# A change to a kernel

A Trainium2 kernel in raw Bass. Each change is traced through the code before it is run; then its result is given, and at the end why.

## The inputs

From the reference program:

~~~python
D_MODEL = 1024
BATCH = 1
SEQ = 1024
DEPTH = 2
N_MIXERS = 2
HEAD_DIM_A = 64
DIL_GROUPS = ((128, 1), (512, 4), (2048, 16))
HEADS_PER_GROUP_A = 6
N_HEADS_A = HEADS_PER_GROUP_A * len(DIL_GROUPS)
WIDTH_A = N_HEADS_A * HEAD_DIM_A
N_BUCKETS = 32
T5_MAX_DISTANCE = 1024
N_HEADS_B = 16
QK_NOPE_DIM = 64
QK_ROPE_DIM = 32
V_HEAD_DIM = 64
Q_LORA_RANK = 256
KV_LORA_RANK = 128
WIDTH_B = N_HEADS_B * V_HEAD_DIM
IN_B = Q_LORA_RANK + KV_LORA_RANK + QK_ROPE_DIM + WIDTH_B
ROPE_THETA = 10000.0
Q_BLOCK = 128
DEPTH_A = (DEPTH + N_MIXERS - 1) // N_MIXERS
DEPTH_B = DEPTH // N_MIXERS
DEEPNORM_ALPHA = (2.0 * DEPTH) ** 0.25
DEEPNORM_BETA = (8.0 * DEPTH) ** -0.25
LN_EPS = 1e-5
RMS_EPS = 1e-6
NEG_INF = -1e30
DA_HEADS = 4
DA_QK_DIM = 64
DA_V_DIM = 2 * DA_QK_DIM
DA_ROT_DIM = DA_QK_DIM // 4
ROPE_THETA_2 = 500000.0
RET_HEADS = 4
RET_QK_DIM = 32
RET_V_DIM = 2 * RET_QK_DIM
RET_THETA = 10000.0
RET_CHUNK = 128
POOL_GROUPS = 4
POOL_DIM = 64
IN_WIDTH = 2560
D_FF = 2816
def setup_inputs(seed=0):
    out = dict(first_inputs(seed))
    for name, value in second_inputs(seed + 1).items():
        if name != "x":
            out[name + "_2"] = value
    return out
def setup_inputs(seed=0):
    import zlib
    import numpy as np
    out = dict(_drawn_inputs(seed))
    spreads = {}
    factors = {'rel_bias': 8.0, 'ada_b': 8.0, 'b_q_norm': 8.0, 'b_w_uq': 7.866, 'b_kv_norm': 8.0}
    for name, (base, spread) in spreads.items():
        noise = np.random.default_rng([zlib.crc32(name.encode()), seed]).standard_normal(out[name].shape)
        drawn = base * np.exp(spread * noise) if base else spread * noise
        out[name] = __import__('jax').numpy.asarray(drawn.astype(out[name].dtype))
    for name, factor in factors.items():
        out[name] = (out[name] * factor).astype(out[name].dtype)
    return out
~~~

## The kernel

This version passes the check below. Parts that the changes do not touch are left out, as marked.

~~~python
import math
from contextlib import ExitStack
import numpy as np
import concourse.bass as bass
from concourse import mybir
F32 = mybir.dt.float32
F32R = mybir.dt.float32r
BF16 = mybir.dt.bfloat16
ALU = mybir.AluOpType
ACT = mybir.ActivationFunctionType
AXX = mybir.AxisListType.X
ALPHA = 4.0 ** 0.25
NS = 11
# ... lines 14 to 71 left out
class Signals:
    def __init__(self):
        self.sems, self.n, self.value, self.emitting = {}, {}, {}, False
        self.program, self.of = None, {}
    def up(self, name, key=None, by=1):
        assert self.of.setdefault(name, self.program) == self.program, (name, self.of[name], self.program)
        self.n[name] = self.n.get(name, 0) + by
        self.value[name, key] = self.n[name]
        return self.sems.get(name), by
    def also(self, name, key):
        self.value[name, key] = self.n[name]
    def at(self, name, key=None):
        return (name, self.value[name, key]) if self.emitting else (name, self.value.get((name, key), 0))
    def last(self, name):
        return name, self.n.get(name, 0)
class Nothing:
    def then_inc(self, sem, by):
        return self
class Queue:
    def __init__(self, sig, eng=None):
        self.sig, self.e, self.passed, self.none = sig, eng, {}, Nothing()
    def wait_ge(self, name, value):
        if self.passed.get(name, 0) < value:
            self.passed[name] = value
            if self.e is not None:
                self.e.wait_ge(self.sig.sems[name], value)
# ... lines 98 to 101 left out
    def activation(self, *a, **k):
        return self.none if self.e is None else self.e.activation(*a, **k)
    def tensor_copy(self, *a):
        return self.none if self.e is None else self.e.tensor_copy(*a)
    def tensor_tensor(self, *a):
        return self.none if self.e is None else self.e.tensor_tensor(*a)
    def tensor_scalar(self, *a):
        return self.none if self.e is None else self.e.tensor_scalar(*a)
    def stt(self, out, a, s, b, o1, o2, **k):
        if self.e is None:
            return self.none
        return self.e.scalar_tensor_tensor(out=out, in0=a, scalar=s, in1=b, op0=o1, op1=o2, **k)
# ... lines 114 to 117 left out
    def reciprocal(self, *a):
        return self.none if self.e is None else self.e.reciprocal(*a)
# ... lines 120 to 125 left out
    def dma_start(self, *a):
        return self.none if self.e is None else self.e.dma_start(*a)
class Banks:
# ... lines 129 to 135 stand in the diff
        self.begin()
    def begin(self):
        self.next, self.holds, self.before = {}, {}, {}
    def take(self, key, ring):
        r = self.RINGS[ring]
        n = self.next.get(ring, 0)
        self.next[ring] = n + 1
        b = r[n % len(r)]
        self.before[key] = [self.holds[x] for x in b if x in self.holds]
        for x in b:
            self.holds[x] = key
        self.bank[key] = b[0]
        return b[0]
    def freed(self, key):
        return [self.sig.at(self.owner.get(k, "evac_a"), k) for k in self.before[key]]
    def of(self, key):
        return self.bank[key]
    def free(self, key, sem):
        self.owner[key] = sem
        return self.sig.up(sem, key)
    def done(self, key):
        return self.sig.at(self.owner.get(key, "evac_a"), key)
class Region:
    def __init__(self, k, off, end, tag):
        self.k, self.off, self.end, self.tag = k, off, end, tag
    def new(self, name, shape, dt=F32):
        t = self.k.place(f"{self.tag}_{name}", shape, dt, self.off)
        size = int(np.prod(shape[1:])) * (2 if dt == BF16 else 4)
        self.off += (size + 31) // 32 * 32
        assert self.off <= self.end, (self.tag, name, self.off - self.end)
        return t
def blk(j):
    return slice(j * 128, j * 128 + 128)
# ... lines 169 to 192 left out
class Kernel:
    def __init__(self, nc, I, out):
        self.nc, self.I, self.out = nc, I, out
        self.S = Signals()
        self.B = Banks(self.S)
# ... lines 198 to 202 left out
    def layout(self):
        nc = self.nc
        off = (nc.sbuf_base + 31) // 32 * 32
        thi = off
        self.end = nc.sbuf_usable_end // 32 * 32
        self.thi = self.place("thi", [128, 9, 1024], F32R, off)
        self.tfi = self.place("tfi", [128, 9, 1024], F32, off)
        off += 36864
        self.tlo = self.place("tlo", [128, 9, 1024], F32R, off)
        self.tfl = self.place("tfl", [128, 9, 1024], F32, off)
# ... lines 213 to 221 left out
        self.ones = c.new("ones", [128, 128])
# ... lines 223 to 240 left out
        gen = off
        v = Region(self, mod + 4096, mod + 16384, "tp")
        self.ohs, self.mk = v.new("oh", [32, 3, 512]), v.new("mk", [6, 3, 512])
# ... lines 244 to 250 stand in the diff
        self.av, self.asg = r.new("v", [128, 5, 384]), r.new("sg", [128, 2, 384])
        self.agh = self.place("da_gh", [128, 8, 384], F32R, mod + 4096)
        agst = self.place("da_gs", [128, 8, 384], F32, r.off)
# ... lines 254 to 258 left out
        self.abias = r.new("bias", [128, 6, 320])
        last = Region(self, small, r.off, "da2")
        self.abias2 = last.new("bias", [128, 6, 128])
        self.yb = [r.new(f"y{i}", [128, 396]) for i in range(2)] + [last.new("y2", [128, 396])]
# ... lines 263 to 285 left out
        last = t.new("e3", [128, 1024])
# ... lines 287 to 294 left out
        self.qh, self.ql = [self.thi[:, 2 * i, :] for i in range(2)], [self.thi[:, 2 * i + 1, :] for i in range(2)]
        self.bp = [self.tfi[:, 4 + i, :] for i in range(3)] + [last[:]]
        def four(x):
            return x.rearrange("p (a b) -> p a b", a=4)
        self.bv = [[x[:, 4 * hf:4 * hf + 4, :] for hf in range(2)] for x in v] + [[four(self.thi[:, 7, half(hf)]) for hf in range(2)]]
# ... lines 300 to 327 left out
        self.it = [here.new(f"it{i}", [128, 512]) for i in range(2)]
# ... lines 329 to 332 left out
        hi, lo = self.w_off, self.w_off + NS * 2048
# ... lines 334 to 378 left out
    def build(self):
        with ExitStack() as ctx:
            self.ps = ctx.enter_context(self.nc.psum_tensor("ps", [128, 8, 512], F32))
# ... lines 382 to 393 left out
            def _(e):
# ... lines 395 to 397 left out
            def _(e):
# ... lines 399 to 401 left out
            def _(e):
# ... lines 403 to 405 left out
            def _(e):
# ... lines 407 to 409 left out
            def _(e):
# ... lines 411 to 415 left out
        self.S.program = program
# ... lines 417 to 496 left out
    def split(self, pool, key):
# ... lines 498 to 501 left out
        pool.tensor_tensor(self.wlo[:, s, 0:w], self.wst[:, s, 0:w], self.whi[:, s, 0:w],
                           ALU.subtract).then_inc(*self.S.up("w_lo", key))
    def pe_tiles(self, pe, st, nk, items, nb, ring, terms, wkey, ready, kready=None, after=None, amid=None):
        S, B = self.S, self.B
        sizes = nb if isinstance(nb, tuple) else (nb,) * -(-len(items) // nb)
        for g, size in enumerate(sizes):
# ... lines 508 to 512 left out
            for k in range(nk):
# ... lines 514 to 516 left out
                for it in group:
# ... lines 518 to 520 left out
                    if kready is not None:
                        pe.wait_ge(*kready(k, it))
                    if k == 0:
                        for event in B.freed((st, it)):
                            pe.wait_ge(*event)
                        for event in ready(it):
# ... lines 527 to 529 left out
                    if k == nk - 1:
                        ins.then_inc(*S.up("tile", (st, it)))
                        if end and it == group[-1]:
                            S.also("tile", ("w", key))
                    elif end and it == group[-1]:
# ... lines 535 to 537 left out
    def nat(self, w, cols, act=None, out=None):
        hi, lo = act or (self.thi, self.tlo)
        def terms(it, k, s, b):
            h, l = hi[:, k, cols(it)], lo[:, k, cols(it)]
            return self.ps[:, b, 0:w], ((h, self.whi[:, s, 0:w]), (h, self.wlo[:, s, 0:w]), (l, self.whi[:, s, 0:w]))
        return terms
    def transposed(self):
        def terms(it, k, s, b):
            c, r = blk(it[0]), half(it[1])
            return self.ps[:, b, :], ((self.whi[:, s, c], self.thi[:, k, r]), (self.whi[:, s, c], self.tlo[:, k, r]),
                                      (self.wlo[:, s, c], self.thi[:, k, r]))
        return terms
    def pe_turn(self, pe, key, blocks, ring, ready):
        b = self.B.take(key, ring)
        for event in self.B.freed(key):
            pe.wait_ge(*event)
        for event in ready:
            pe.wait_ge(*event)
        for i, x in enumerate(blocks):
            k, m = x.shape[0], x.shape[-1]
            ins = pe.transpose(self.ps[0:m, b, i * 128:i * 128 + k], x, self.ident[0:k, 0:k])
        ins.then_inc(*self.S.up("turned", key))
    def act_hi(self, act, key, kt, n, j, after=()):
# ... lines 561 to 564 left out
        act.activation(self.thi[:, kt:kt + n, blk(j)], src, ACT.Copy).then_inc(*self.S.up("hi", key))
    def dve_lo(self, dve, key, kt, n, j):
        dve.wait_ge(*self.S.at("hi", key))
        src = self.ps[:, self.B.of(key), 0:128 * n].rearrange("p (a b) -> p a b", a=n)
        dve.tensor_tensor(self.tlo[:, kt:kt + n, blk(j)], src, self.thi[:, kt:kt + n, blk(j)].bitcast(F32),
                          ALU.subtract).then_inc(*self.B.free(key, "evac_v"))
    def T_ready(self, st, j):
        return self.B.done(("T", st, j, 1))
    def pe_start(self, q):
# ... lines 574 to 590 stand in the diff
            for i in range(4):
                ins = q.matmul(self.ps[:, b, i:i + 1], self.amb[:, which, blk(i)], self.ones[:, 0:1], start=True, stop=True)
            ins.then_inc(*S.up("turned", col))
    def act_start(self, q):
        S, I = self.S, self.I
        q.dma_start(self.ident[:], I["k_ident"]).then_inc(*S.up("ld_ident", None, 16))
        q.dma_start(self.lamt[:], I["c"].rearrange("o (p k) -> p (o k)", k=8)).then_inc(*S.up("ld_c", None, 16))
        q.wait_ge(*S.at("ld_c"))
        q.activation(self.cc[:, 0:8], self.lamt[:], ACT.Silu).then_inc(*S.up("silu"))
# ... lines 600 to 620 stand in the diff
            q.wait_ge(*self.S.at("turned", key))
            q.activation(self.xT[:, 4 * h:4 * h + 4, blk(j)],
                         self.ps[:, self.B.of(key), :].rearrange("p (a b) -> p a b", a=4), ACT.Copy).then_inc(
                *self.B.free(key, "evac_a"))
    def dve_start(self, q):
        S, B, ps = self.S, self.B, self.ps
        q.memset(self.ones[:], 1.0).then_inc(*S.up("set", "ones"))
        q.memset(self.epst[:, 0:1], 1e-5).then_inc(*S.up("set", "eps5"))
# ... lines 629 to 656 stand in the diff
            q.tensor_scalar(acc, w, c, None, ALU.mult).then_inc(*S.up("m_use", key))
# ... lines 658 to 668 stand in the diff
    def m_four(self, h, which, i):
        t = (self.tfl if which else self.tfi)[:, 4 * h + 2 * i:4 * h + 2 * i + 2, :]
        return t.rearrange("p a (k n) -> p (a k) n", k=2)
    def pe_gate_sum(self, q, h):
        S, B = self.S, self.B
        key = ("gsum", h)
        b = B.take(key, "a3")
# ... lines 676 to 678 left out
        q.matmul(self.ps[:, b, :], self.ones[:], self.gate[0][:, half(h)], start=True, stop=True).then_inc(*S.up("tile", key))
    def dve_gate_sum(self, q, h):
        key = ("gsum", h)
        q.wait_ge(*self.S.at("tile", key))
        q.tensor_copy(self.gate[0][:, half(h)], self.ps[:, self.B.of(key), :]).then_inc(*self.B.free(key, "evac_v"))
    def sp_dilated(self, sp):
        win, src = self.I["a_w_in"][0], self.I["ada_w"][0].rearrange("(p k) n -> p k n", k=8)
        for h in range(2):
            for which in range(2):
                n = which * 1024 + h * 512
                for i in range(2):
                    sem = f"ld_s{4 * h + 2 * which + i}"
                    sp.dma_start(self.m_four(h, which, i), src[:, 4 * i:4 * i + 4, n:n + 512]).then_inc(
                        *self.S.up(sem, ("ada0", h, which, 4 * i), 16))
                    for k in range(4 * i, 4 * i + 4):
                        self.S.also(sem, ("ada0", h, which, k))
# ... lines 695 to 697 left out
        for g in range(3):
# ... lines 699 to 702 left out
            sp.wait_ge(*(self.S.at("tile", (("ag", g - 1), 7)) if g else self.S.at("lo", ("x", 7))))
# ... lines 704 to 709 left out
    def a_columns(self, n, g, k):
        c0 = n * 1152 + g * 384
        return self.I["a_w_in"][0][blk(k), c0:c0 + 384]
    def sp_second(self, sp, g):
        S, I = self.S, self.I
        if g == 0:
            sp.wait_ge(*S.at("turned", ("col", 1, 1)))
# ... lines 717 to 739 left out
    def pe_second(self, q, n):
        S, B = self.S, self.B
        if n < 0:
            return self.pe_gate_sum(q, n + 2)
        b = B.take(("ar", n), "a3")
# ... lines 745 to 747 left out
        q.matmul(self.ps[0:1, b, :], self.ones[:, 0:1], self.am, start=True, stop=True).then_inc(*S.up("tile", ("ar", n)))
    def dve_second_weigh(self, q, x):
        S, n, k = self.S, x // 8 - 2, x % 8
# ... lines 751 to 757 left out
    def dve_second(self, q, n):
        S, B = self.S, self.B
# ... lines 760 to 764 left out
        q.stt(row, self.ps[0:1, B.of(("ar", n)), :], 1.0 if n // 2 == 1 else 0.0, row, ALU.add, ALU.add).then_inc(
            *B.free(("ar", n), "evac_v"))
    def pool_dilated(self, q):
        S = self.S
        for g in range(3):
# ... lines 770 to 774 left out
            for k in range(8):
                q.tensor_copy(self.agh[:, k, :], self.agst[k]).then_inc(*S.up("gw_hi", (g, k)))
                q.wait_ge(*S.at("gw_hi", (g, k)))
                q.tensor_tensor(self.agl[k], self.agst[k], self.agh[:, k, :], ALU.subtract).then_inc(*S.up("gw_lo", (g, k)))
    def pe_dilated(self, q, g):
        S, B, ps = self.S, self.B, self.ps
        ready = lambda it: [S.at("lo", ("x", 7))]
        def made(it, k, s, b):
            c, r, p = blk(it[0]), half(it[1]), plane(max(g - 1, 0), k)
            return ps[:, b, :], ((self.whi[:, s, c], self.thi[:, p, r]), (self.whi[:, s, c], self.tlo[:, p, r]),
# ... lines 785 to 791 stand in the diff
                for event in B.freed(("tb", n)):
                    q.wait_ge(*event)
                q.matmul(ps[0:6, b, :], self.rb[:, n * 6:n * 6 + 6], self.ohs[:, n, :], start=True,
# ... lines 795 to 798 left out
        for t in range(2):
            B.take((("av", g), t), "proj")
# ... lines 801 to 806 left out
        for i in range(48 + 4):
            for u in (i, i + 1) if i < 48 and i % 2 == 0 else ():
                j, h = u // 6, u % 6
                k0, w, _, _ = geometry(g, j)
                p = slice(64 * (h % 2), 64 * (h % 2) + 64)
                key = ("as", g, u)
                b = B.take(key, "s3")
# ... lines 814 to 819 left out
            if 2 <= i < 50:
                u = i - 2
                key = ("at", g, u)
                b = B.take(key, "t3")
# ... lines 824 to 826 left out
                for n, (c, w, _) in enumerate(geometry(g, u // 6)[3]):
                    ins = q.transpose(ps[0:w, b, blk(n)], self.sb[u % 3][:, c:c + w], self.ident[:])
                ins.then_inc(*S.up("turned", key))
            if 3 <= i < 51:
# ... lines 831 to 833 left out
                if h == 0:
                    B.take(key, "o3")
# ... lines 836 to 857 left out
    def dense_steps(self, g, i):
        j, u = i // 6, i % 6
        t = j + 2
        steps = [("v", t, k) for k in range(8) if t < self.v_tiles(g)] + [("g", j, k) for k in range(8)]
# ... lines 862 to 868 left out
    TURNS = ((0, 4), (4, 4), (8, 1))
    def pe_y_turn(self, q, j, n, ring):
        c0, m = self.TURNS[n]
        self.pe_turn(q, ("T", "y", j, n), [(self.y01[:, c // 3, blk(c % 3)] if c < 6 else self.yb[j % 3][:, blk(c - 6)])
                                           for c in range(c0, c0 + m)], ring, [self.S.at("y_scaled", j)])
    def pe_eighth(self, q, key, g, k, rows, whi, wlo):
# ... lines 875 to 878 left out
        hi, lo = self.thi[:, plane(g, k), rows], self.tlo[:, plane(g, k), rows]
        q.matmul(out, hi, whi, start=(k == 0), stop=False)
        q.matmul(out, hi, wlo, start=False, stop=False)
        return q.matmul(out, lo, whi, start=False, stop=(k == 7))
    def pe_values(self, q, g, t, k):
        S = self.S
# ... lines 885 to 895 left out
        S = self.S
# ... lines 897 to 924 left out
    def act_dilated(self, q, g):
        S, B, ps = self.S, self.B, self.ps
# ... lines 927 to 929 left out
        else:
            q.wait_ge(*S.at("lo", ("x", 7)))
        for it in items_T(3, 4):
            key = (("aq", g), it)
            q.wait_ge(*S.at("tile", key))
            q.activation(*self.scatter_T(self.aq, g, *it, B.of(key)), ACT.Copy).then_inc(*B.free(key, "evac_a"))
        for k in range(8) if g else ():
# ... lines 937 to 939 left out
            q.activation(*self.sorted_plane(self.thi, g, k), ACT.Copy).then_inc(*S.up("perm_hi", (g, k)))
# ... lines 941 to 955 left out
        for i in range(48 + 4):
            if i < 48:
# ... lines 958 to 961 left out
                q.activation(s, s, ACT.Exp, scale=-1.0, bias=y[:, h:h + 1],
# ... lines 963 to 967 left out
            if i < 48 and i % 6 == 5:
                j = i // 6
                key = (("ag", g), j)
                q.wait_ge(*S.at("tile", key))
                if j >= 2:
# ... lines 973 to 979 stand in the diff
                j = (i - 3) // 6
                if g == 0:
                    dst = self.d_y[blk(j), g, :]
# ... lines 983 to 991 left out
        key = (("av", g), t)
# ... lines 993 to 996 left out
    def copy_pt(self, q, g, u):
        S, B, ps = self.S, self.B, self.ps
        key = ("at", g, u)
        b = B.of(key)
        sem = "evac_v" if u % 2 else "evac_a"
        rows = [w for _, w, _ in geometry(g, u // 6)[3]]
# ... lines 1003 to 1013 left out
    def dve_dilated(self, q, g):
        S, B, ps = self.S, self.B, self.ps
        if g == 0:
            q.wait_ge(*S.at("ld_tb"))
            for n in range(3):
                q.wait_ge(*S.at("tile", ("tb", n)))
                q.stt(self.mk[:, n, :], ps[0:6, B.of(("tb", n)), :], 8.0, self.mk[:, n, :], ALU.mult,
                      ALU.add).then_inc(*B.free(("tb", n), "evac_v"))
        else:
            q.wait_ge(*S.at("pv", ("a", g - 1, 47)))
        for n, it in enumerate(items_T(3, 4)):
            for k in range(8) if g and n == 4 else ():
# ... lines 1026 to 1028 left out
                q.tensor_copy(*self.sorted_plane(self.tlo, g, k)).then_inc(*S.up("perm_lo", (g, k)))
            key = (("ak", g), it)
            q.wait_ge(*S.at("tile", key))
            q.tensor_copy(*self.scatter_T(self.ak, g, *it, B.of(key))).then_inc(*B.free(key, "evac_v"))
        n = (256, 320, 128)[g]
        for i in range(48 + 4):
            if i < 48:
                j, h = i // 6, i % 6
                _, w, c0, _ = geometry(g, j)
                key = ("as", g, i)
                e1 = n - c0 - w
                bv = (self.abias2 if g == 2 else self.abias)[:, h, n - 1 - c0:e1 - 1 if e1 else None:-1]
# ... lines 1041 to 1052 left out
                q.tensor_tensor_reduce(self.sb[i % 3][:, 0:w], ps[:, B.of(key), 0:w], bv, -0.125, 3.0e38, ALU.add, ALU.min,
                                       self.row_stats(g, j)[:, h:h + 1]).then_inc(*B.free(key, "evac_v"))
# ... lines 1055 to 1058 left out
            if g < 2 and i < 48 and 1 <= i % 6 <= 4:
                self.dve_second_weigh(q, self.second_at(g, i))
            if i > 0 and i % 6 == 0:
# ... lines 1062 to 1072 stand in the diff
                q.wait_ge(*S.at("pv", ("a", g, i - 3)))
                q.wait_ge(*B.done((("ag", g), j)))
                y = self.yb[j % 3 if g == 2 else j % 2]
                if g == 2:
                    if j >= 3:
# ... lines 1078 to 1084 stand in the diff
    def act_y_load(self, q, j):
        if j:
            q.wait_ge(*self.S.at("turned", ("T", "y", j - 1, 1)))
# ... lines 1088 to 1092 left out
    def act_combine(self, q, i):
        S = self.S
        j = (i - 7) // 6
        if (i - 7) % 6 == 0 and 0 <= j < 8:
            e = self.weights(j)[0]
            q.wait_ge(*S.at("y_less", j))
            q.activation(e, e, ACT.Exp).then_inc(*S.up("y_exp", j))
# ... lines 1100 to 1105 left out
    def dve_combine(self, q, i):
        S = self.S
        def tt(o, a, b, op, key=None):
            q.tensor_tensor(o, a, b, op).then_inc(*S.up("v_seq", key))
            q.wait_ge(*S.last("v_seq"))
# ... lines 1111 to 1115 left out
        if (i - 7) % 6 == 0 and 0 <= j < 8:
            e, _, m = self.weights(j)
# ... lines 1118 to 1123 left out
            q.tensor_tensor(e, wide(m), sa[:, :, 0:6], ALU.subtract).then_inc(*S.up("y_less", j))
        j = (i - 8) // 6
        if (i - 8) % 6 == 0 and 0 <= j < 8:
# ... lines 1127 to 1130 left out
            tt(m, t[:, 0], t[:, 1], ALU.add)
            tt(m, m, t[:, 2], ALU.add)
            q.reciprocal(m, m).then_inc(*S.up("v_seq"))
            q.wait_ge(*S.last("v_seq"))
# ... lines 1135 to 1146 left out
        S = self.S
# ... lines 1148 to 1155 left out
    TAIL = {"a": 3, "b": 5, "m": 3, "f": 3}
# ... lines 1157 to 1162 left out
    def rows_at(self, st, t):
        last = self.TAIL[self.kind(st)]
# ... lines 1165 to 1185 left out
        for key in self.following(st)[:self.EARLY[self.kind(st)]]:
# ... lines 1187 to 1201 left out
    def pe_out(self, q, st):
# ... lines 1203 to 1210 left out
        def amid(t, k):
# ... lines 1212 to 1229 left out
    def pe_row(self, q, st, j, n, last=False):
# ... lines 1231 to 1251 left out
    def act_store(self, q, st, j):
        to = self.row_source(st)[1]
        q.wait_ge(*self.S.at("row_zp" if self.kind(st) in "ab" else "row_z", (st, j)))
# ... lines 1255 to 1259 left out
    def act_row(self, q, st, j, n):
        S, r, kind = self.S, self.rows[st], self.kind(st)
# ... lines 1262 to 1271 left out
        if kind in "ab" and n == 0:
# ... lines 1273 to 1276 left out
            q.activation(self.stat(j, 14), self.stat(j, 13), ACT.Sqrt, bias=self.eps[1e-5]).then_inc(*S.up("row_sd", (st, j)))
        elif kind in "ab" and n == 1:
            q.wait_ge(*S.at("row_nb", (st, j)))
            q.activation(z, z, ACT.Identity, scale=self.stat(j, 15), bias=self.stat(j, 16)).then_inc(
# ... lines 1281 to 1284 left out
        elif kind in "mf" and n == 0:
            if kind == "m":
                q.wait_ge(*self.B.done((("out", st, 1), j)))
            else:
                q.wait_ge(*S.at("evac_v", (("fin", st[1]), j, 1)))
# ... lines 1290 to 1301 left out
    def act_rms(self, q, r, z, ss, sd, key):
        S = self.S
        q.activation(r["junk"][:], z, ACT.Square, accum_out=ss).then_inc(*S.up("a_seq"))
        q.wait_ge(*S.last("a_seq"))
        q.activation(sd, ss, ACT.Sqrt, scale=1.0 / 1024, bias=self.eps[1e-6]).then_inc(*S.up("row_sd", key))
    def act_out(self, q, st):
        S, I, r, kind = self.S, self.I, self.rows[st], self.kind(st)
# ... lines 1309 to 1312 left out
        elif kind == "b":
            q.wait_ge(*S.at("lo", ("by", *self.Y_ORDER[-1])))
# ... lines 1315 to 1338 left out
    def dve_row(self, q, st, j, n):
        S, r, kind = self.S, self.rows[st], self.kind(st)
# ... lines 1341 to 1347 left out
        if kind in "ab" and n == 0:
            q.wait_ge(*self.B.done((("out", st, 1), j)))
            q.wait_ge(*S.at(xrs, (st, j)))
            q.stt(z, xr, ALPHA, z, ALU.mult, ALU.add).then_inc(*S.up("row_x", (st, j)))
# ... lines 1352 to 1354 left out
            q.wait_ge(*S.last("v_seq"))
            q.bn_aggr(self.stat(j, 12, 2), self.stat(j, 0, 12)).then_inc(*S.up("row_mv", (st, j)))
        elif kind in "ab" and n == 1:
            q.wait_ge(*S.at("row_sd", (st, j)))
            q.reciprocal(self.stat(j, 15), self.stat(j, 14)).then_inc(*S.up("v_seq"))
            q.wait_ge(*S.last("v_seq"))
            q.stt(self.stat(j, 16), self.stat(j, 12), -1.0, self.stat(j, 15), ALU.mult, ALU.mult).then_inc(
                *S.up("row_nb", (st, j)))
        elif kind == "a" and n == 2:
# ... lines 1364 to 1371 left out
            q.tensor_tensor(h, h, self.msh[:], ALU.add).then_inc(*S.up("row_h", (st, j)))
        elif (kind == "b" and n == 4) or (kind in "mf" and st != ("f", 1) and n == 2):
            q.wait_ge(*S.at("row_sd", ("pre", st, j)))
            q.reciprocal(self.stat(j, 19), self.stat(j, 18)).then_inc(*S.up("v_seq"))
            q.wait_ge(*S.last("v_seq"))
# ... lines 1377 to 1379 left out
            q.stt(h, z, self.stat(j, 19), r["gpre"][:], ALU.mult, ALU.mult).then_inc(*S.up("row_h", (st, j)))
        elif kind in "mf" and n == 1:
            q.wait_ge(*S.at("row_sd", ("post", st, j)))
            q.reciprocal(self.stat(j, 2), self.stat(j, 1)).then_inc(*S.up("v_seq"))
            q.wait_ge(*S.last("v_seq"))
            q.wait_ge(*S.at("ld_gain", st))
            q.stt(z, z, self.stat(j, 2), r["g1"][:], ALU.mult, ALU.mult).then_inc(*S.up("v_seq"))
# ... lines 1387 to 1391 left out
        S, r, kind = self.S, self.rows[st], self.kind(st)
# ... lines 1393 to 1414 left out
        S, r, kind = self.S, self.rows[st], self.kind(st)
# ... lines 1416 to 1447 left out
    def pe_latent(self, q):
        S = self.S
        def amid(g, k):
# ... lines 1451 to 1454 left out
        for h in range(2):
# ... lines 1456 to 1458 left out
            self.pe_tiles(q, ("bg", h), 8, list(range(8)), 4, "proj", self.nat(512, blk), lambda k: ("bg", h, k), ready,
                          amid=amid_gate)
# ... lines 1461 to 1468 left out
        S, B, I, ps = self.S, self.B, self.I, self.ps
# ... lines 1470 to 1526 left out
    def dve_latent(self, q):
        S, B, ps = self.S, self.B, self.ps
        t4 = [self.btmp[:, i, :] for i in range(4)]
        def scale(j):
# ... lines 1531 to 1565 left out
        S = self.S
        def step(o, a, b, op):
            q.tensor_tensor(o, a, b, op).then_inc(*S.up("v_seq"))
# ... lines 1569 to 1589 left out
        S = self.S
# ... lines 1591 to 1636 left out
        S, B = self.S, self.B
        w = ("head", h)
        s = self.slot(w)
        key = ("piece", h, what, hf)
# ... lines 1641 to 1670 left out
        S, B = self.S, self.B
        key, x, r = ("piece", h, what, hf), h % 2, half(hf)
# ... lines 1673 to 1692 left out
        S, B = self.S, self.B
        key, x, r = ("piece", h, what, hf), h % 2, half(hf)
# ... lines 1695 to 1701 left out
            q.tensor_tensor(self.qs[:], p, self.msh[:, r], ALU.mult).then_inc(*B.free(key, "evac_v"))
# ... lines 1703 to 1716 left out
        key, x, r = ("piece", h, "q", hf), h % 2, half(hf)
# ... lines 1718 to 1721 left out
        S, B, ps = self.S, self.B, self.ps
# ... lines 1723 to 1769 left out
        S, B, ps = self.S, self.B, self.ps
# ... lines 1771 to 1802 left out
    def act_head_exp(self, q, u):
        S, B = self.S, self.B
        if 0 <= u < 128:
# ... lines 1806 to 1812 left out
            q.activation(self.bp[u % 4], self.ps[:, b:b + 2, :].rearrange("p a b -> p (a b)"), ACT.Exp,
                         bias=self.bstat(u, 0), accum_out=self.bstat(u, 1)).then_inc(*B.free(("bs", u), "exp"))
            S.also("exp", ("b", u))
    def dve_heads(self, q):
        S, B, ps = self.S, self.B, self.ps
        for p in self.first_pieces():
            self.dve_piece(q, *p)
        for i in range(128 + 4):
            if i >= 5 and i % 2 == 1:
                p = (i - 5) // 2
                _, o, r = self.head_out(p)
# ... lines 1824 to 1853 left out
    def sp_mix(self, sp, l):
        S, win, prev = self.S, self.I["w_in_2"][l], self.before_mix(l)
        for i, n in enumerate(self.PARTS):
            c0 = (0, 512, 1024, 1536)[n]
# ... lines 1858 to 1893 left out
        S = self.S
# ... lines 1895 to 1903 left out
    def pe_mix(self, q, l):
        S, B = self.S, self.B
# ... lines 1906 to 1910 left out
        for n in self.PARTS:
            def amid(b, k):
# ... lines 1913 to 1928 left out
        S, B = self.S, self.B
        key = ("fill", l, n)
# ... lines 1931 to 1959 left out
        S, B, ps = self.S, self.B, self.ps
        key = ("fill", l, n)
# ... lines 1962 to 1972 left out
    def act_mix(self, q, l):
        S, B, I, ps = self.S, self.B, self.I, self.ps
# ... lines 1975 to 1979 left out
        def turned(name, j):
            key = ("ct", l, name, j)
            q.wait_ge(*S.at("turned", key))
            q.activation((self.cq if name == "q" else self.ck)[:, :, blk(j)],
                         ps[:, B.of(key), :].rearrange("p (a b) -> p a b", a=4), ACT.Copy,
                         scale=64.0 ** -0.5 if name == "q" else 1.0).then_inc(*B.free(key, "evac_a"))
# ... lines 1986 to 2028 left out
        S, B = self.S, self.B
# ... lines 2030 to 2075 left out
        S, B = self.S, self.B
        key = ("lam", l)
# ... lines 2078 to 2084 left out
        S, t = self.S, self.lamt
        q.wait_ge(*S.at("ld_lam", l))
        q.tensor_tensor(t[0:64, 4:5], t[0:64, 4:5], t[0:64, 5:6], ALU.mult).then_inc(*S.up("v_seq"))
# ... lines 2088 to 2090 left out
        S, B, t = self.S, self.B, self.lamt
        q.wait_ge(*B.done(("lam", l)))
        q.tensor_tensor(t[:, 2:3], t[:, 1:2], t[:, 0:1], ALU.subtract).then_inc(*S.up("v_seq"))
# ... lines 2094 to 2100 left out
        S, I = self.S, self.I
# ... lines 2102 to 2130 left out
        S, B, ps = self.S, self.B, self.ps
# ... lines 2132 to 2164 left out
        S, B, ps = self.S, self.B, self.ps
# ... lines 2166 to 2190 left out
        S, B, ps = self.S, self.B, self.ps
# ... lines 2192 to 2236 left out
    def act_exp(self, q, l, i):
        S, B, ps = self.S, self.B, self.ps
        w = self.UNITS[i][1] + 1
        for mp in range(2):
# ... lines 2241 to 2248 left out
            q.activation(dst[:, 0:w, :], ps[:, b:b + 2, :].rearrange("p a (c e) -> p (a c) e", e=128)[:, 0:w, :], ACT.Exp,
                         bias=self.cstat(i, 2 + mp), accum_out=self.cstat(i, 4 + mp)).then_inc(*B.free(key, "exp"))
# ... lines 2251 to 2258 left out
        S, B, ps = self.S, self.B, self.ps
# ... lines 2260 to 2318 left out
        S = self.S
# ... lines 2320 to 2333 left out
        S, B, ps = self.S, self.B, self.ps
# ... lines 2335 to 2369 left out
        S, B, ps = self.S, self.B, self.ps
# ... lines 2371 to 2386 left out
        S, B, ps = self.S, self.B, self.ps
# ... lines 2388 to 2401 left out
            q.tensor_tensor(self.it[a][:], ps[:, B.of(key), :], self.dec[:], ALU.mult).then_inc(*B.free(key, "evac_v"))
# ... lines 2403 to 2408 left out
                q.tensor_tensor(self.um[:], ps[:, B.of(key), 0:256], self.blkm[:], ALU.mult).then_inc(*B.free(key, "evac_v"))
# ... lines 2410 to 2427 left out
        S = self.S
# ... lines 2429 to 2437 left out
        S = self.S
# ... lines 2439 to 2462 left out
        S, B = self.S, self.B
        key = ("win", l, m, hf)
# ... lines 2465 to 2498 left out
    def sp_mlp(self, sp, l):
        S, wu = self.S, self.I["w_up_2"][l]
# ... lines 2501 to 2507 left out
        for m in range(2, self.FF):
            slots = self.up_slots(l, m)
            for role in self.LOADED:
# ... lines 2511 to 2518 left out
                col = 128 * m + (2816 if role in ("S3", "A22") else 0)
# ... lines 2520 to 2547 left out
        S = self.S
# ... lines 2549 to 2557 left out
        S = self.S
# ... lines 2559 to 2565 left out
    def split_slot(self, pool, s, key, hi=True):
        h, lo, raw = self.wslot(s)
# ... lines 2568 to 2572 left out
        S = self.S
        for key in self.following(("m", l))[self.EARLY["m"]:]:
# ... lines 2575 to 2608 left out
        S, B, ps = self.S, self.B, self.ps
# ... lines 2610 to 2617 left out
                self.pe_tiles(q, ("up", l, m), 8, [(0, hf), (1, hf)], 2, "up0", plain, lambda k: ("up", l, m, k // 2), ready)
# ... lines 2619 to 2623 left out
    def pe_block(self, q, l, m):
        S, B = self.S, self.B
# ... lines 2626 to 2629 left out
        for role, x, b in self.PRODUCTS:
# ... lines 2631 to 2640 left out
            hi, lo, _ = self.wslot(slots[role])
# ... lines 2642 to 2649 left out
    def pe_down(self, q, l):
        S, B, ps = self.S, self.B, self.ps
        for p in range(2):
# ... lines 2653 to 2656 left out
            def step(j, h, k):
# ... lines 2658 to 2666 left out
                gh, gl, _ = self.hid[n % 8]
                wh, wl, _ = self.wslot(self.down_slots(l)[e % 14])
# ... lines 2669 to 2699 left out
    def act_mlp(self, q, l):
        S, B, I, ps = self.S, self.B, self.I, self.ps
        st = ("f", l)
        def first(m, hf):
            for s, (u, t) in enumerate(((self.ua, self.ta), (self.ub, self.tb))):
# ... lines 2705 to 2713 left out
                q.activation(t[:, half(hf)], ps[:, B.of(key), :], ACT.Identity, scale=self.cw[:, 2, tile:tile + 1],
                             bias=self.cbi[:, tile:tile + 1]).then_inc(*B.free(key, "evac_a"))
# ... lines 2716 to 2767 left out
    def act_sums_hi(self, q, l, m):
        S, slots = self.S, self.up_slots(l, m)
        q.wait_ge(*S.at("u_sum", (l, m, "S4")))
        for role in ("S2", "S3", "S1", "S4"):
            h, _, raw = self.wslot(slots[role])
            q.activation(h, raw, ACT.Copy).then_inc(*S.up("s_hi", ("u7", l, m, role)))
    def act_tap(self, q, l, m, s):
        S, tile = self.S, 22 * s + m
# ... lines 2776 to 2784 left out
        q.activation(t[:], u[:, 2:1026], ACT.Identity, scale=self.cw[:, 2, tile:tile + 1],
                     bias=self.cbi[:, tile:tile + 1]).then_inc(*S.up("tap", (l, m, s)))
# ... lines 2787 to 2789 left out
    def act_feature(self, q, l, n):
        h, _, raw = self.hid[n % 8]
        q.wait_ge(*self.S.at(f"ld_s{n % 8}", (l, n)))
        q.activation(h, raw, ACT.Copy).then_inc(*self.S.up("h_hi", (l, n)))
    def dve_feature(self, q, l, n):
        h, lo, raw = self.hid[n % 8]
        q.wait_ge(*self.S.at("h_hi", (l, n)))
        q.tensor_tensor(lo, raw, h.bitcast(F32), ALU.subtract).then_inc(*self.S.up("h_lo", (l, n)))
    def dve_mlp(self, q, l):
        S, B, ps = self.S, self.B, self.ps
# ... lines 2800 to 2817 left out
        def low(name):
            q.wait_ge(*S.at("t_hi", (l, name)))
            q.tensor_tensor(self.tl[name][:], self.tw[name][:], self.th[name][:].bitcast(F32), ALU.subtract).then_inc(
                *S.up("t_lo", (l, name)))
# ... lines 2822 to 2831 left out
            q.stt(t[:], u[:, 1:1025], self.cw[:, 1, tile:tile + 1], t[:], ALU.mult, ALU.add).then_inc(*S.up("v_seq"))
# ... lines 2833 to 2844 left out
            q.tensor_tensor(self.u2, ps[:, B.of(key), :], self.m1, ALU.add).then_inc(*B.free(key, "evac_v"))
# ... lines 2846 to 2863 left out
            q.tensor_tensor(self.ua[:, 514:1026], ps[:, B.of(key), :], self.u2, ALU.add).then_inc(*B.free(key, "evac_v"))
# ... lines 2865 to 2867 left out
            q.tensor_tensor(self.ub[:, 2:514], ps[:, B.of(key), :], self.u2, ALU.add).then_inc(*B.free(key, "evac_v"))
# ... lines 2869 to 2904 left out
                q.tensor_copy(z[:, j, half(h)], ps[:, B.of(key), :]).then_inc(*B.free(key, "evac_v"))
# ... lines 2906 to 2917 left out
        S, slots = self.S, self.up_slots(l, m)
# ... lines 2919 to 2947 left out
    I = {n: nc.dram_tensor("in_" + n, list(a.shape), mybir.dt.from_np(a.dtype), kind="ExternalInput").ap()
         for n, a in arrays.items()}
# ... lines 2950 to 2960 left out
~~~

## The check

Each version is built for the chip and then run in the instruction-level simulator with its race detector on. The run must end, and the outputs must be finite and agree with the reference within bounds. A version can fail by a data race, a semaphore race, a deadlock, NaN or inf, wrong values, a read of memory that it has not written, or a refusal by the build. The simulator fills memory that was never written with NaN and refuses most reads of bytes that still belong to an earlier tile.

## Change 1, to the kernel above

~~~diff
--- before.py
+++ after.py
@@ -129,7 +129,7 @@
     RINGS = {"proj": [(0,), (1,), (2,), (3,)], "tr4": [(4,), (5,), (6,), (7,)], "s2": [(0, 1), (2, 3)],
              "s3": [(0,), (1,)], "t3": [(2,), (3,)], "d3": [(4,), (5,)], "o3": [(6,)], "a3": [(7,)], "t2": [(4,), (5,)], "o2": [(6,), (7,)],
              "all": [(i,) for i in range(8)],
-             "up0": [(i,) for i in (0, 1, 4, 5, 2, 3, 6, 7)], "q6": [(i,) for i in range(6)], "r2": [(6,), (7,)], "tq": [(i,) for i in (6, 7, 2, 3, 6, 7)],
+             "up0": [(i,) for i in (0, 1, 4, 5, 2, 3, 6, 7)], "q6": [(i,) for i in range(6)], "r2": [(6,), (7,)], "c0": [(0,), (1,)], "tq": [(i,) for i in (6, 7, 2, 3, 6, 7)],
              "dn": [(i % 8,) for i in range(4, 12)], "o1": [(6,)], "f1": [(7,)]}
     def __init__(self, sig):
         self.sig, self.owner, self.bank = sig, {}, {}
@@ -244,7 +244,7 @@
         self.rb = self.va[0:32, 0:18]
         r = Region(self, gen, self.end, "xin")
         self.xT = r.new("xT", [128, 8, 1024])
-        self.xb = [r.new(f"x{i}", [128, 1024]) for i in range(4)]
+        self.xb = r.new("x", [128, 8, 1024])
         self.ab, self.mc = r.new("ab", [16, 128]), r.new("mc", [128, 16])
         r = Region(self, gen, self.end, "da")
         self.aq, self.ak = r.new("q", [128, 3, 1024]), r.new("k", [128, 3, 1024])
@@ -574,17 +574,18 @@
         S = self.S
         q.wait_ge(*S.at("ld_ident"))
         for j in range(8):
+            if j == 4:
+                self.pe_turn(q, "ab", [self.ab[:]], "tr4", [S.at("ld_ab")])
+                q.wait_ge(*S.at("set", "ones"))
+                self.pe_columns(q, 0)
             for h in range(2):
-                self.pe_turn(q, ("xT", j, h), [self.xb[j % 4][:, blk(4 * h + i)] for i in range(4)], "tr4",
-                             [S.at(f"x{j % 4}", j)])
-        self.pe_turn(q, "ab", [self.ab[:]], "tr4", [S.at("ld_ab")])
-        q.wait_ge(*S.at("set", "ones"))
-        self.pe_columns(q, 0)
+                self.pe_turn(q, ("xT", j, h), [self.xb[:, j, blk(4 * h + i)] for i in range(4)], "tr4",
+                             [S.at(f"x{j // 2}", j // 2)])
     def pe_columns(self, q, h):
         S, B = self.S, self.B
         for which in range(2):
             col = ("col", h, which)
-            b = B.take(col, "r2")
+            b = B.take(col, "r2" if h else "c0")
             q.wait_ge(*S.at("m_use", ("ada0", h, which, 7)))
             for event in B.freed(col):
                 q.wait_ge(*event)
@@ -600,21 +601,22 @@
         q.dma_start(self.rope[:], I["k_rope8"]).then_inc(*S.up("ld_rope", 0, 16))
         q.dma_start(self.rope2[:], I["k_rope2"]).then_inc(*S.up("ld_rope", None, 16))
         q.dma_start(self.ab[:], I["ada_b"][0, 0:2048].rearrange("(t p) -> t p", p=128)).then_inc(*S.up("ld_ab", None, 16))
+        for i in range(4):
+            q.dma_start(self.xb[:, 2 * i:2 * i + 2, :], I["x"][0, 256 * i:256 * i + 256, :].rearrange("(j p) d -> p j d", p=128)
+                        ).then_inc(*S.up(f"x{i}", i, 16))
         q.wait_ge(*S.at("set", "gate"))
         q.dma_start(self.gate[0][0:1, :], I["ada_b"][0:1, 2048:3072]).then_inc(*S.up("ld_ada", 0, 16))
-        for j in range(8):
-            if j >= 4:
-                self.act_x_copy(q, j - 4)
-            q.dma_start(self.xb[j % 4][:], I["x"][0, blk(j), :]).then_inc(*S.up(f"x{j % 4}", j, 16))
         for n, (a, b) in enumerate(((self.ohs[:], "k_oh"), (self.rb, "rel_bias"), (self.mk[:], "k_msk"))):
             q.dma_start(a, I[b]).then_inc(*S.up("ld_tb", None, 16))
-        for j in range(4, 8):
+        for j in range(8):
             self.act_x_copy(q, j)
         for h in range(2):
             q.wait_ge(*self.B.done(("col", h, 1)))
             for k in range(4 * h, 4 * h + 4):
                 q.activation(self.thi[:, k, :], self.xT[:, k, :], ACT.Identity, scale=self.mc[:, 8 + k:9 + k],
                              bias=self.mc[:, k:k + 1]).then_inc(*S.up("hi", ("x", k)))
+                q.activation(self.tfl[:, k, :], self.xT[:, k, :], ACT.Identity, scale=self.mc[:, 8 + k:9 + k],
+                             bias=self.mc[:, k:k + 1]).then_inc(*S.up("x_mod", k))
     def act_x_copy(self, q, j):
         for h in range(2):
             key = ("xT", j, h)
@@ -629,28 +631,31 @@
         q.memset(self.epst[:, 1:2], 1e-6).then_inc(*S.up("set", "eps"))
         q.memset(self.gate[0][:], 0.0).then_inc(*S.up("set", "gate"))
         q.wait_ge(*S.at("silu"))
-        for which in range(2):
-            self.dve_ada0(q, 0, which)
+        for h, which in ((0, 0), (0, 1)):
+            self.dve_ada0(q, h, which, range(8))
         q.wait_ge(*S.at("turned", "ab"))
         q.tensor_copy(self.mc[:], ps[:, B.of("ab"), 0:16]).then_inc(*B.free("ab", "evac_v"))
-        q.wait_ge(*B.done("ab"))
-        for h in range(2):
-            for which in range(2):
-                if h:
-                    self.dve_ada0(q, 1, which)
+        self.dve_ada0(q, 1, 0, range(8))
+        def columns(h):
             for which in range(2):
                 col = ("col", h, which)
                 o = self.mc[:, which * 8 + h * 4:which * 8 + h * 4 + 4]
                 q.wait_ge(*S.at("turned", col))
                 q.stt(o, ps[:, B.of(col), 0:4], float(which), o, ALU.add, ALU.add).then_inc(*B.free(col, "evac_v"))
-            q.wait_ge(*B.done(col))
-            for k in range(4 * h, 4 * h + 4):
-                q.tensor_scalar(self.tfl[:, k, :], self.xT[:, k, :], self.mc[:, 8 + k:9 + k], self.mc[:, k:k + 1], ALU.mult,
-                                ALU.add).then_inc(*S.up("x_mod", k))
-                q.wait_ge(*S.at("x_mod", k))
-                q.wait_ge(*S.at("hi", ("x", k)))
-                q.tensor_tensor(self.tlo[:, k, :], self.tfl[:, k, :], self.thi[:, k, :].bitcast(F32),
-                                ALU.subtract).then_inc(*S.up("lo", ("x", k)))
+        def low(k):
+            q.wait_ge(*S.at("x_mod", k))
+            q.tensor_tensor(self.tlo[:, k, :], self.tfl[:, k, :], self.thi[:, k, :].bitcast(F32),
+                            ALU.subtract).then_inc(*S.up("lo", ("x", k)))
+        columns(0)
+        low(0)
+        low(1)
+        self.dve_ada0(q, 1, 1, range(4))
+        low(2)
+        self.dve_ada0(q, 1, 1, range(4, 8))
+        low(3)
+        columns(1)
+        for k in range(4, 8):
+            low(k)
     def dve_weigh(self, q, acc, w, k, key, first):
         S, c = self.S, self.cc[:, k:k + 1]
         if first:
@@ -658,11 +663,11 @@
         else:
             q.stt(acc, w, c, acc, ALU.mult, ALU.add).then_inc(*S.up("m_use", key))
         q.wait_ge(*S.at("m_use", key))
-    def dve_ada0(self, q, h, which):
+    def dve_ada0(self, q, h, which, steps):
         S = self.S
         if h:
             q.wait_ge(*S.at("turned", ("col", 0, which)))
-        for k in range(8):
+        for k in steps:
             w = ("ada0", h, which, k)
             q.wait_ge(*S.at(f"ld_s{4 * h + 2 * which + k // 4}", w))
             self.dve_weigh(q, self.amb[:, which, :], self.m_four(h, which, k // 4)[:, k % 4, :], k, w, k == 0)
@@ -785,7 +790,7 @@
                                  (self.wlo[:, s, c], self.thi[:, p, r]))
         if g == 0:
             self.pe_tiles(q, ("aq", 0), 8, items_T(3, 4), 6, "q6", made, lambda k: ("aq", 0, k), lambda it: [],
-                          lambda k, it: S.at("lo", ("x", k)), amid=lambda _, k: self.pe_columns(q, 1) if k == 4 else None)
+                          lambda k, it: S.at("lo", ("x", k)), amid=lambda _, k: self.pe_columns(q, 1) if k == 3 else None)
             q.wait_ge(*S.at("ld_tb"))
             for n in range(3):
                 b = B.take(("tb", n), "r2")
@@ -973,7 +978,7 @@
                     q.wait_ge(*B.done(("ao", g, j - 2)))
                 elif g:
                     q.wait_ge(*B.done(("ao", g - 1, j + 6)))
-                q.activation(self.asg[:, j % 2, :], ps[:, B.of(key), 0:384], ACT.Exp, scale=-1.0).then_inc(*S.up("gexp", (g, j)))
+                q.activation(self.asg[:, j % 2, :], ps[:, B.of(key), 0:384], ACT.Tanh, scale=0.5).then_inc(*S.up("gexp", (g, j)))
             if g == 2:
                 self.act_combine(q, i)
             if g < 2 and 3 <= i < 51 and (i - 3) % 6 == 5:
@@ -1062,11 +1067,7 @@
                 j = i // 6 - 1
                 a, key = self.asg[:, j % 2, :], (("ag", g), j)
                 q.wait_ge(*S.at("gexp", (g, j)))
-                q.tensor_scalar(a, a, 1.0, None, ALU.add).then_inc(*S.up("v_seq"))
-                q.wait_ge(*S.last("v_seq"))
-                q.reciprocal(a, a).then_inc(*S.up("v_seq"))
-                q.wait_ge(*S.last("v_seq"))
-                q.tensor_tensor(a, ps[:, B.of(key), 0:384], a, ALU.mult).then_inc(*B.free(key, "evac_v"))
+                q.stt(a, a, 1.0, ps[:, B.of(key), 0:384], ALU.add, ALU.mult).then_inc(*B.free(key, "evac_v"))
             if 3 <= i < 51 and (i - 3) % 6 == 5:
                 j = (i - 3) // 6
                 key = ("ao", g, j)
@@ -1078,7 +1079,7 @@
                         q.wait_ge(*S.at("turned", ("T", "y", j - 3, 2)))
                     elif j < 2:
                         q.wait_ge(*S.at(f"st_y{j}", (1, 6 + j)))
-                q.tensor_tensor(y[:, 0:384], ps[:, B.of(key), 0:384], self.asg[:, j % 2, :], ALU.mult).then_inc(
+                q.stt(y[:, 0:384], ps[:, B.of(key), 0:384], 0.5, self.asg[:, j % 2, :], ALU.mult, ALU.mult).then_inc(
                     *B.free(key, "evac_v"))
             if g == 2:
                 self.dve_combine(q, i)
~~~

### Trace

1. The hunks, in order:
- RINGS gains "c0" = banks 0, 1.
- xb becomes one [128, 8, 1024] F32 tile (32 KiB, was 16 KiB in four tiles); ab and mc move up 16 KiB.
- pe_start puts "ab" and pe_columns(0) before the x transposes of j = 4..7; x waits become x{j // 2}.
- pe_columns(0) takes "c0", pe_columns(1) takes "r2".
- act_start issues four paired x DMAs early, does all eight copies in a row, and adds ACT writes of tfl with x_mod.
- dve_start drops the waits on "ab", "col" and "hi", and interleaves `low(k)` with ada0(1, 1).
- dve_ada0 takes a step range.
- The amid of the first dilated projection moves from k == 4 to k == 3.
- The gate changes from Exp to Tanh; DVE uses one stt for it, and the final product gains a 0.5.

2. Space and aliasing. xin needs 32768 + 32768 + 512 + 64 = 66112 bytes from gen. The offset of gen is in omitted lines, so no total can be formed; Region.new asserts the end. mc now sits at gen + 66048, inside what the da region may use. The aq writes wait for lo ("x", 7) and the ak writes follow it on DVE. The load loop of sp_dilated also waits for that event at g = 0. lo 7 follows x_mod 7, the last ACT read of xT and mc. No early writer is visible.

3. x loads. DMA i fills xb[:, 2i:2i+2, :] from rows 256i..256i+255; the "(j p) d -> p j d" split is on the DRAM side, and the SBUF partition stays dim 0. Each x{i} rises once by 16. PE for j = 0 waits x0, j = 5 waits x2, j = 7 waits x3. No slot is reused, so no WAR wait is needed. Closed.

4. PE banks by hand. tr4 takes n = 0..7 for j = 0..3 (banks 4,5,6,7,4,5,6,7). "ab" is n = 8, bank 4, and waits for the copy of ("xT", 2, 0). Then (4,0) bank 5, (4,1) bank 6, (5,0) bank 7, (5,1) bank 4 (waits "ab" on evac_v), (6,0) bank 5, (6,1) bank 6, (7,0) bank 7, (7,1) bank 4. Columns 0 take banks 0 and 1 with no earlier holder shown. q6 later takes bank 0 and, through `holds`, waits for col (0, 0). Columns 1 take 6 and 7, and the three "tb" takes land on 6, 7, 6 as before. Banks are guarded.

5. Can the new order deadlock? PE columns(0) waits m_use (0,0,7) and (0,1,7); DVE emits both before any wait on PE. The "ab" turn precedes columns(0) and needs ACT copies only to (2,0), which PE has fed. DVE ada0(1,0) waits turned col (0,0). Before PE's k = 3 stop, columns(1) needs m_use (1,1,7); DVE reaches it after low(0), low(1), low(2), which need ACT's x_mod 0..2 and those need only columns 0. lo 4 needs columns(1), issued by PE before k = 4. The position of the amid call is in omitted lines, but k == 3 is earlier than the k == 4 that passed. No cycle.

6. Ada weights under the activations. m_four(0, 1, i) is tfl planes 0..3, and ACT now writes tfl[:, k] for k = 0..3. It waits B.done(("col", 0, 1)), a DVE increment after all ada0(0, *) steps. Planes 4..7 hold h = 1 weights and are written after col (1, 1), after all ada0(1, *). Closed.

7. Dropped waits on DVE. mc is written by the copy with evac_v, then read by the stt in columns(0) with no wait on "ab". Eight weigh steps lie between, each followed by a wait on its m_use. The Trainium skill describes VectorE as strict FIFO and finds that one intervening op removes the stale read, so a wait on a later DVE instruction covers the copy. low(k) drops "hi" but waits x_mod k, which ACT issues after hi k; ScalarE is strict FIFO too, and the counting semaphores already rest on in-order completions. Acceptable.

8. Who orders xT on ACT? Its writer is `q.activation(self.xT[:, 4 * h:4 * h + 4, blk(j)], ...` with evac_a. The next reader is `q.activation(self.thi[:, k, :], self.xT[:, k, :], ...)`, also on ACT. The reader's only wait is `q.wait_ge(*self.B.done(("col", h, 1)))`. Before the change, xT used n = 0..15 and columns(0) took banks 6 and 7 of "r2", held by (7,0) and (7,1). So PE waited for the last two copies before the column matmuls, DVE waited for PE, and ACT waited for DVE: a full completion chain back to ACT's own writes.

9. The same chain after the change, for h = 0. ACT waits evac_v of col (0,1); DVE waited turned col (0,1); PE issued that before the transposes of j = 4..7, on banks 0 and 1 with no `freed` event. The latest copy PE waited for is (2,0), through "ab". ACT's waits on turned (7,0) and (7,1) add the copies of (5,0) and (5,1), the previous holders of banks 7 and 4. Nothing covers (6,0) or (7,0).

10. First trip of the reader: k = 0 reads xT[:, 0, 0:1024]. Columns 896..1023 come from copy (7,0), with only copy (7,1) and waits between. Columns 768..895 come from (6,0). Is same-engine order enough? The Trainium skill warns that a same-engine read-after-write is not safe without a semaphore, and measured stale reads also for a ScalarE accumulator used as the next op's scale. The kernel keeps the rule: act_rms waits `S.last("a_seq")` between two dependent activations. Copy (7,1) stands between as one intervening ACT op; the page's finding for that remedy is about DVE, and it is not a semaphore edge. Unlike step 7, no later ACT completion is waited on either: the col event can be met long before, since it does not depend on copies 4..7. So this pair is unordered.

11. For h = 1, columns(1) takes bank 6 (held by (6,1)) and bank 7 (held by (7,0)), and q6 on bank 4 waited for (7,1). All copies are then covered. The fault is confined to k = 0..3, blocks 6 and 7, in both hi and x_mod reads.

12. Gate. t = tanh(g/2), a = (t + 1)·g, y = 0.5·o·a = o·g·sigmoid(g), the old value. Each stt has one PSUM tensor operand. The DVE read of asg waits gexp; the final product still waits B.done(("ag", g), j), and ACT's rewrite waits B.done of "ao". The removed v_seq waits served only the in-place steps now gone. Closed.

13. Weighing. Arithmetic, banks and progress hold. The lost edge in steps 8 to 10 exists on every schedule: moving columns(0) to "c0" and ahead of j = 4..7 removed the only semaphore path from the late xT copies to ACT's reads. A race detector that asks for a semaphore on same-engine dependences, as the kernel's style implies, reports xT at the first modulation activation. The remaining doubt is whether it accepts ACT's queue order. The forecast is a data race on xT.

Verdict before the run: it fails with a data race (chance of passing: 27 in 100).

### Result

The version failed with a data race.

~~~text
RaceCondition: Single-core race (core 0)
READ(xin_xT_73) without proper synchronization with prior op WRITE(xin_xT_73) which is Activation instruction #27, but this READ is only synchronized with Activation instructions through #26.
Prior Instruction I-23023 : ACT Activation wait:S[turned]>=16 out=[dt.float32@xin_xT_73_set+768:[[8192, 128], [1024, 4], [1, 128]]] in=[dt.float32@ps_set+2560:[[4096, 128], [1, 512]], 0, 1, 0] func=ActivationFunctionType.Copy  update:S[evac_a]++1
Current Instruction I-23031 : ACT Activation wait:S[evac_v]>=3 out=[dt.float32r@thi_49_set:[[9216, 128], [1, 1024]]] in=[dt.float32@xin_xT_73_set:[[8192, 128], [1, 1024]], dt.float32@xin_mc_76_set:[[16, 128], [1, 1]], dt.float32@xin_mc_76_set+8:[[16, 128], [1, 1]], 0] func=ActivationFunctionType.Identity  update:S[hi]++1
~~~

## Trying a fix

Steps 8 to 10 found this: the write at `set+768` is copy (6,0), from bank 5 after `turned` 16; the k = 0 read waits only `evac_v` 3. Instruction #26 is copy (5,1), the last covered. ACT must wait for copy (7,1), covering both halves.

~~~diff
--- before.py
+++ after.py
@@ -611,4 +611,5 @@
         for j in range(8):
             self.act_x_copy(q, j)
+        q.wait_ge(*self.B.done(("xT", 7, 1)))
         for h in range(2):
             q.wait_ge(*self.B.done(("col", h, 1)))
~~~

The wait asks `evac_a` for the count of copy (7,1), the last of sixteen, so every xT write has completed before either half is modulated. No deadlock should follow: the copies need only PE transposes, whose bank and `ab` waits do not depend on the modulation. No space or count changes. The residual risk is a second race hidden behind this one, in the Tanh gate or in left-out lines; steps 5, 6 and 12 make that unlikely. Chance of passing: 88 in 100.

The patched version passed the check.

The run confirms that one wait on `evac_a` clears the race and that nothing behind it fails the check; it was not run on a chip. The patch cures the fault: plane 0 reads its eight blocks from the eight copies (j, 0), and the count of copy (7,1) covers all of them. It gives up only the start of modulation before copy (7,1) completes. "the copies need only PE transposes" omits `pe_columns(q, 0)`, queued ahead of the late transposes on `m_use`, also independent of modulation.

## Why change 1 failed

The deciding rule, from the message, is that ACT queue order alone does not synchronize a same-engine read after write. Before the change the column matmuls' bank waits carried the late copies' completion back to ACT.

Chip harm is unclear. The Trainium skill calls same-engine read-after-write unsafe without a semaphore, but finds that one intervening op removes staleness on VectorE; here at least copy (7,1) intervenes.

The trace in hindsight. The forecast was right. Steps 8 to 10 decided it, and the message bears them out.

The result settles step 13's open doubt: the detector does not accept ACT's queue order. The patched version, which differs only by the added wait, passed, so the space that step 2 could not total fits, and the amid position that step 5 took from omitted lines does no harm under the check. Step 5's "those need only columns 0" leaves out the sixteen copies queued ahead of `x_mod` on ACT; they need the late transposes, which PE issues before columns(1), so its finding of no cycle stands. The pass also agrees with the closures of the dropped DVE waits (step 7) and the Tanh gate (step 12), though no run tested those hunks alone.

To carry over. When matmuls are moved earlier or to other PSUM banks, check whether their bank-free waits were also the only semaphore path ordering one engine's earlier SBUF writes before its own later reads. Count which copy the remaining waits still cover.
